# A change to a kernel

A Trainium2 kernel in raw Bass. Each change is traced through the code before it is run; then its result is given, and at the end why.

## The inputs

From the reference program:

~~~python
D_MODEL = 1024
BATCH = 1
SEQ = 256
DEPTH = 1
ATTN_HEADS = 8
ATTN_KV_GROUPS = 2
HEAD_DIM = 64
IDX_HEADS = 4
IDX_DIM = 64
TOPK_MAX = 256
Q_BLOCK = 128
NUM_BUCKETS = 32
MAX_DISTANCE = 128
HGRN_HEADS = 4
HGRN_DIM = 128
HGRN_CHUNK = 64
CONV_W = 512
CONV_K = 3
D_FF = 4 * D_MODEL
ATTN_W = ATTN_HEADS * HEAD_DIM
KV_W = ATTN_KV_GROUPS * HEAD_DIM
HGRN_W = HGRN_HEADS * HGRN_DIM
N_BRANCH = 3
EPS = 1e-6
SPLITS = (ATTN_W, KV_W, KV_W,
          IDX_HEADS * IDX_DIM, IDX_DIM, IDX_HEADS,
          HGRN_W, HGRN_W, HGRN_W, HGRN_W,
          CONV_W, CONV_W, CONV_W,
          N_BRANCH * D_MODEL)
D_IN_PROJ = sum(SPLITS)
DEPTH_2 = 2
CHUNK = 64
QBLOCK = 128
H_FOX = 8
H_CHK = 8
N_LEFT_CHUNKS = 8
BAND = (N_LEFT_CHUNKS + 1) * CHUNK
REL_CLIP = 256
N_REL = CHUNK - 1 + REL_CLIP + 1
FORGET_BIAS = 3.0
H_SB = 8
H_MLA = 8
Q_LORA = 384
KV_LORA = 256
NOPE_DIM = 64
ROPE_DIM = 32
V_DIM = 64
ROPE_THETA = 10000.0
D_FF_2 = 4 * D_MODEL
N_EVEN = (DEPTH_2 + 1) // 2
def setup_inputs(seed=0):
    out = dict(first_inputs(seed))
    for name, value in second_inputs(seed + 1).items():
        if name != "x":
            out[name + "_2"] = value
    return out
def setup_inputs(seed=0):
    import zlib
    import numpy as np
    out = dict(_drawn_inputs(seed))
    spreads = {}
    factors = {'q_norm_g': 8.0,
     'k_norm_g': 8.0,
     'hgrn_norm_g': 8.0,
     'ln_mlp_g': 3.003,
     'norm_mix_2': 2.672,
     'rel_bias_2': 4.986,
     'q_norm_2': 8.0,
     'kv_norm_2': 7.033}
    for name, (base, spread) in spreads.items():
        noise = np.random.default_rng([zlib.crc32(name.encode()), seed]).standard_normal(out[name].shape)
        drawn = base * np.exp(spread * noise) if base else spread * noise
        out[name] = __import__('jax').numpy.asarray(drawn.astype(out[name].dtype))
    for name, factor in factors.items():
        out[name] = (out[name] * factor).astype(out[name].dtype)
    return out
~~~

## The kernel

This version passes the check below. Parts that the changes do not touch are left out, as marked.

~~~python
from contextlib import ExitStack
import concourse.bass as bass
import numpy as np
from concourse import mybir
F32 = mybir.dt.float32
F32R = mybir.dt.float32r
I32 = mybir.dt.int32
ALU = mybir.AluOpType
ACT = mybir.ActivationFunctionType
AX = mybir.AxisListType
P = 128
S = 256
TT = S // P
D = 1024
KT = D // P
# ... lines 16 to 25 left out
HB = 32
# ... lines 27 to 69 left out
JOBS, UNITS = plan()
# ... lines 71 to 88 left out
def model(nc, stream, const, small, pos, relb, rb2, gfin, x_in, scratch, out):
    with ExitStack() as ctx:
# ... lines 91 to 93 left out
        def sem(name):
            if name not in sems:
                sems[name] = ctx.enter_context(nc.semaphore(name))
            return sems[name]
# ... lines 98 to 102 left out
        Y = [sb("y_hi", [P, 2, 4, S], F32R), sb("y_lo", [P, 2, 4, S], F32R)]
        Y8 = [y[:].rearrange("p a b c -> p (a b) c") for y in Y]
        cst = sb("cst", [P, N_CONST])
        sml = sb("sml", [P, N_SMALL])
        bm = sb("bm", [P, 8, 3 * P])
# ... lines 108 to 110 left out
        ps = ctx.enter_context(nc.psum_tensor("ps", [P, 8, 512], F32))
        W0, W1, W2, W3 = 4, 5, 6, 7
# ... lines 113 to 120 left out
        def c3(ap, **k):
            return ap.rearrange("p (a b) -> p a b", **k)
        def cs(col, n=P):
            return cst[:, col:col + n]
        hz = c3(area(1024, 0), a=4)
        hqf = c3(area(1024), a=4)
        hin = c3(area(1024), a=TT)
        hE = area(1024)
        hW = area(1024)
# ... lines 130 to 150 left out
        khT = c3(hz.rearrange("p a b -> p (a b)"), a=TT)
        ho = c3(hF, a=TT)
        up_e = cbT.rearrange("p a b -> p (a b)").rearrange("p (a b) -> p a b", a=TT)
        mixed = arena[:, 9 * 1024 + 512:9 * 1024 + 512 + 2048].rearrange("p (a b) -> p a b", a=TT)
# ... lines 155 to 158 left out
        ir0 = c3(hE[:, 0:512], a=4)
        ir1 = c3(hW, a=4)
# ... lines 161 to 163 left out
        y_tok = qraw
# ... lines 165 to 217 left out
        def last_unit(name):
            return JOBS[name]["u0"] + JOBS[name]["n"] - 1
        by_vector = ("fq", "fk", "bq", "bk", "sq", "sk")
        emptied = [n for n in JOBS if JOBS[n]["kind"] in "TF" and not n.startswith("wo") and n not in by_vector]
        count, evac_no = 0, {}
        for n in JOBS:
# ... lines 224 to 226 left out
            elif JOBS[n]["kind"] == "M":
                evac_no[n] = count
                count += NG
        pair_of, c = {}, 0
        for n in JOBS:
            pair_of[n] = c % 2
# ... lines 233 to 238 stand in the diff
        def _(sp):
            for t in range(TT):
                sp.dma_start(x[:, t, :], x_in[t * P:(t + 1) * P, :]).then_inc(sem(f"x_in{t}"), 16)
            sp.dma_start(cst[:, 0:P], const[:, 0:P]).then_inc(sem("id_in"), 16)
# ... lines 243 to 252 left out
            for u in range(RAW, JOBS["mlp0"]["u0"] + 60):
                load(u)
            sp.dma_start(Hank2, bass.AP(rb2.tensor, 0, [[1, P], [400, 8], [1, S]])).then_inc(sem("hank"), 16)
            for u in range(JOBS["mlp0"]["u0"] + 60, UNITS):
                load(u)
                if u == JOBS["mlp2"]["u0"] + 30:
# ... lines 259 to 264 left out
        def _(pe):
# ... lines 266 to 271 left out
            order = [n for n in JOBS]
            pairs = []
            for n in order:
                k = JOBS[n]["kind"]
# ... lines 276 to 282 left out
                    pairs += [((n, 0), None), ((n, 1), None)]
            idx = {n: i for i, (n, _) in enumerate(pairs)}
            def pair_free(key):
                i = idx[key]
# ... lines 287 to 293 stand in the diff
                    j["bank"] = pair_free(name)
                pe.wait_ge(sem("lo_done"), u + 1)
                b = j["bank"]
                if j["kind"] == "F":
                    o = ps[:, b + k // 2, (k % 2) * S:(k % 2 + 1) * S]
# ... lines 299 to 304 stand in the diff
                    kts = range(k * j["kpu"], min((k + 1) * j["kpu"], j["nkt"]))
                    for t in range(TT):
                        for kt in kts:
                            c = (kt - kts[0]) * w
# ... lines 309 to 314 stand in the diff
                return hT[0][:, kt, c], hT[1][:, kt, c]
            def y_of(slot):
                def f(kt, t):
                    c = slice(t * P, (t + 1) * P)
                    return Y[0][:, slot, kt, c], Y[1][:, slot, kt, c]
                return f
            def tr(o, i, n=P):
                return pe.transpose(o, i, cst[0:n, C_ID:C_ID + n])
            def turn_x(i, half):
                for b in (2 * half, 2 * half + 1):
                    for t in range(TT):
                        if b == 2 * half:
                            pe.wait_ge(sem("x_ok"), 4 * (i - 1) + TT * half + t + 1)
                        for k in (2 * b, 2 * b + 1):
# ... lines 329 to 334 stand in the diff
                for b in range(4):
                    for k in (2 * b, 2 * b + 1):
                        for t in range(TT):
                            m = tr(ps[:, W0 + b, (k % 2) * S + t * P:(k % 2) * S + (t + 1) * P],
# ... lines 339 to 342 left out
            def att_logits(a, n, q, k):
                t, h = divmod(n, 8)
# ... lines 345 to 348 left out
                pe.matmul(ps[:, W0 + n % 2, 0:w], q(h, t), k(h, w), start=True, stop=True).then_inc(sem("att_qk"), 1)
            def att_turn(a, n):
# ... lines 351 to 355 left out
                for kt in range(t + 1):
                    m = tr(ps[:, W2, kt * P:(kt + 1) * P], Pb[:, n % 2, kt * P:(kt + 1) * P])
                m.then_inc(sem("att_tr"), 1)
            def att_values(a, n, v):
                t, h = divmod(n, 8)
# ... lines 361 to 368 left out
            def att_step(a, n, q, k, v):
                if n == 0:
                    att_logits(a, 0, q, k)
                if n < 15:
                    att_logits(a, n + 1, q, k)
                att_turn(a, n)
                if n >= 1:
                    att_values(a, n - 1, v)
                if n == 15:
                    att_values(a, 15, v)
            def tok_to_feat(src):
                for b in range(2):
                    for k in (2 * b, 2 * b + 1):
                        for t in range(TT):
                            m = tr(ps[:, W0 + b, (k % 2) * S + t * P:(k % 2) * S + (t + 1) * P],
# ... lines 384 to 394 left out
            def hgrn(hd, stage):
                if stage == 0:
                    pe.wait_ge(sem("hg_f"), 1)
                    for t in range(TT):
                        c = slice(t * P, (t + 1) * P)
                        m = pe.matmul(ps[:, W0, c], c3(hW, a=4)[:, hd, c], c3(hF, a=4)[:, hd, c],
                                      start=True, stop=True)
                    m.then_inc(sem("hg_a"), 1)
                    for t in range(TT):
                        c = slice(t * P, (t + 1) * P)
                        m = tr(ps[:, W1, c], c3(hX, a=4)[:, hd, c])
                    m.then_inc(sem("hg_kt"), 1)
                elif stage == 1:
                    pe.wait_ge(sem("hg_i4"), hd + 1)
                    pe.wait_ge(sem("hg_ktc"), hd + 1)
                    for t in range(TT):
                        m = pe.matmul(ps[:, W2 if t == 0 else W1, :], khT[:, t, hd * P:(hd + 1) * P], i4[:, t, :],
                                      start=True, stop=True)
                        m.then_inc(sem("hg_u"), 1)
                else:
                    pe.wait_ge(sem("hg_am"), hd + 1)
                    if hd >= 1:
                        pe.wait_ge(sem("hg_oc"), hd)
                    for t in range(TT):
                        o = ps[:, W3, t * P:(t + 1) * P]
                        m = pe.matmul(o, hA[:, t, :], hin[:, t, hd * P:(hd + 1) * P], start=True, stop=True)
                        for b in range(P // HB):
                            n = t * (P // HB) + b
                            if n == 0:
                                continue
                            pe.wait_ge(sem("hg_s"), 7 * hd + n)
                            m = pe.matmul(ps[b * HB:(b + 1) * HB, W3, t * P:(t + 1) * P],
                                          c3(hE, a=4)[:, hd, n * HB:(n + 1) * HB], hS[:, n, :],
                                          start=False, stop=True, skip_group_check=True)
                    m.then_inc(sem("hg_o"), 1)
            seq = []
            for name in ("aq", "akv", "iqk", "hf", "hq", "hi", "cc", "ch", "cb", "hg"):
                seq += [(name, k, h_all) for k in range(JOBS[name]["n"])]
            for b, slot in ((2, 0), (1, 1), (0, 0)):
                for nm, X in ((f"g{b}0", h_all), (f"g{b}1", h_all), (f"u{b}0", y_of(slot)), (f"u{b}1", y_of(slot))):
                    seq += [(nm, k, X) for k in range(JOBS[nm]["n"])]
# ... lines 436 to 442 stand in the diff
                    pe.matmul(ps[0:8, W0, 0:384], stat[0:32, 232:240], cst[0:32, C_OH:C_OH + 384],
                              start=True, stop=True).then_inc(sem("t5_ps"), 1)
                if u == 9:
                    pe.wait_ge(sem("qk_n"), 1)
                    pe.wait_ge(sem("t5_row"), 1)
                    for t in range(TT):
                        m = tr(ps[:, W0, t * P:(t + 1) * P], kvw[:, t, 0:P])
                    for j in range(4):
                        for t in range(TT):
                            m = tr(ps[:, W1 + j // 2, (j % 2) * S + t * P:(j % 2) * S + (t + 1) * P],
                                   qraw[:, t, j * P:(j + 1) * P])
                    m.then_inc(sem("qk_tr"), 1)
                if u == 10:
                    pe.wait_ge(sem("evac"), evac_no["iqk"] + 1)
                    pe.wait_ge(sem("qk_T"), 1)
                    for t in range(TT):
                        w = P * (t + 1)
                        for h in range(4):
                            g = slice(64 * (h % 2), 64 * (h % 2) + 64)
                            o = ps[:, (W2 if t == 0 else W0) + h % 2, (h // 2) * w:(h // 2 + 1) * w]
                            m = pe.matmul(o, iqk[g, h // 2, t * P:(t + 1) * P], iqk[g, 2, 0:w], start=True, stop=True)
                        m.then_inc(sem("idx"), 1)
                if u == 22:
                    pe.wait_ge(sem("hank"), 16)
                    pe.wait_ge(sem("idx_r"), 2)
                    for g in range(4):
                        pe.matmul(ps[:, W0 + g, :], cs(C_FLIP), Hank[:, 2 * g:2 * g + 2, :],
                                  start=True, stop=True).then_inc(sem("bm_ps"), 1)
                if 24 <= u < 40:
# ... lines 472 to 498 stand in the diff
            def mlp(i):
                base = JOBS[f"mlp{i}"]["u0"]
                def up(g, u):
                    b = pair_free((f"mlp{i}", g))
                    for k in range(4):
                        pe.wait_ge(sem("lo_done"), u + k + 1)
                        o = ps[:, b + k // 2, (k % 2) * S:(k % 2 + 1) * S]
                        for kt in range(KT):
                            if g == 0 and k == 0 and kt % 2 == 0:
                                pe.wait_ge(sem("n_lo"), 4 * (2 * i + 1) + kt // 2 + 1)
                            m = three(o, wsl(u + k, kt * P, (kt + 1) * P), h_all(kt), kt == 0, kt == KT - 1)
                        m.then_inc(sem("used"), 1)
                def down(g, u):
                    pe.wait_ge(sem("m_lo"), NG * i + g + 1)
                    for k in range(4):
                        pe.wait_ge(sem("lo_done"), u + k + 1)
                        half = k // 2
                        for t in range(TT):
                            for q in range(2):
                                kt = 2 * (k % 2) + q
                                m = three(ps[:, W0 + TT * half + t, :], y_of(g % 2)(kt, t),
# ... lines 520 to 533 left out
            def out_unit(name, k):
                j = JOBS[name]
                u = j["u0"] + k
                kh, half, q = k // 4, (k // 2) % 2, k % 2
                if k in (0, 2):
                    j[half] = pair_free((name, half))
                pe.wait_ge(sem("lo_done"), u + 1)
                for t in range(TT):
                    for kk in range(2):
                        kt = 2 * q + kk
                        m = three(ps[:, j[half] + t, :], y_of(kh)(kt, t), wsl(u, kk * 512, (kk + 1) * 512),
# ... lines 545 to 552 left out
            def spread_rs(i):
                pe.wait_ge(sem("n_rs"), i)
                pe.wait_ge(sem("n_lo"), 8 * i + 4)
                for t in range(TT):
                    m = pe.matmul(ps[:, W3, t * P:(t + 1) * P], rs[:, t:t + 1].to_broadcast([P, P]), cs(C_ID),
# ... lines 558 to 566 left out
            seq = [(n, k) for n in ("fq", "fa", "fk", "fv", "bq", "bk", "bv") for k in range(JOBS[n]["n"])]
            for u, (name, k) in enumerate(seq):
                unit(name, k, h_all, 2 if u == 0 else None)
                if u == 1:
                    spread_rs(1)
                if u == 5:
                    pe.wait_ge(sem("fx_n"), 1)
                    pe.matmul(ps[:, W0, 0:8], cs(C_TRI), fa[:, 0, :], start=True, stop=True)
                    pe.matmul(ps[:, W0, 8:16], cs(C_ONE), fa[:, 0, :], start=True, stop=False)
                    pe.matmul(ps[:, W0, 8:16], cs(C_TRI), fa[:, 1, :], start=False, stop=True).then_inc(sem("fx_cn"), 1)
                for h in range(2 * (u - 6), 2 * (u - 5)) if 6 <= u < 10 else ():
# ... lines 578 to 580 left out
                    pe.matmul(ps[:, b, 0:S], fa[:, 0, h:h + 1].to_broadcast([P, P]), cst[:, C_TRI:C_TRI + S],
                              start=True, stop=True)
                    pe.matmul(ps[:, b, P:S], fa[:, 1, h:h + 1].to_broadcast([P, P]), cs(C_TRI),
                              start=False, stop=True, skip_group_check=True).then_inc(sem("fx_bc"), 1)
                if u == 11:
                    pe.wait_ge(sem("fx_bm"), 8)
                    pe.wait_ge(sem("hank"), 32)
                    for g in range(4):
                        pe.matmul(ps[:, W0 + g, :], cs(C_FLIP), Hank2[:, 2 * g:2 * g + 2, :],
# ... lines 590 to 658 left out
            for u, (name, k) in enumerate(seq):
                if name == "uq0" and k == 0:
                    pe.wait_ge(sem("la_lo"), 1)
                X = {"uq0": lat(0, 3), "uq1": lat(0, 3), "kn": lat(1, 2), "vn": lat(1, 2)}.get(name, h_all)
# ... lines 663 to 701 left out
        def _(act):
# ... lines 703 to 707 left out
            def hi(u):
# ... lines 709 to 713 left out
                act.activation(whi[:, u % RING, :], raw[:, u % RAW, :], ACT.Copy).then_inc(sem("hi_done"), 1)
            def evac(name, dst, func=ACT.Copy, scale=1.0, wait=None, rows=None):
                j = JOBS[name]
                b = 2 * pair_of[name]
                act.wait_ge(sem("used"), last_unit(name) + 1)
# ... lines 719 to 725 left out
                if rows is not None:
# ... lines 727 to 731 left out
            def hi_x(i, b):
                act.wait_ge(sem("n_tr"), 4 * i + b + 1)
                for k in (2 * b, 2 * b + 1):
                    m = act.activation(hT[0][:, k, :], ps[:, W0 + b, (k % 2) * S:(k % 2 + 1) * S], ACT.Copy,
                                       scale=sml[:, GAIN[i] + k:GAIN[i] + k + 1])
                m.then_inc(sem("n_hi"), 1)
            def squares(i, half):
                for t in range(TT):
                    c = TT * half + t
                    act.wait_ge(sem("x_ok"), 4 * (i - 1) + c + 1)
                    act.activation(junk, x[:, t, half * 512:(half + 1) * 512], ACT.Square,
                                   accum_out=ss[:, c:c + 1]).then_inc(sem("n_ss"), 1)
                    act.wait_ge(sem("n_ss"), TT + 4 * (i - 1) + c + 1)
            def norm(i, half):
                hi_x(i, 2 * half)
                hi_x(i, 2 * half + 1)
                squares(i, half)
# ... lines 749 to 752 left out
            def att_step(a, n):
                def exps(n):
                    N = 16 * a + n
                    w = P * (n // 8 + 1)
                    act.wait_ge(sem("att_nmx"), N + 1)
                    if n >= 2:
                        act.wait_ge(sem("att_tr"), N - 1)
                    act.activation(Pb[:, n % 2, 0:w], Lb[:, n % 2, 0:w], ACT.Exp, bias=nmx[:, n:n + 1],
                                   accum_out=sums[:, n:n + 1]).then_inc(sem("att_exp"), 1)
                def copy(n):
                    N = 16 * a + n
                    w = P * (n // 8 + 1)
                    act.wait_ge(sem("att_tr"), N + 1)
                    if n >= 2:
                        act.wait_ge(sem("att_pv"), N - 1)
                    act.activation(PTb[:, n % 2, 0:w], ps[:, W2, 0:w], ACT.Copy).then_inc(sem("att_ptc"), 1)
                exps(n)
                if n >= 1:
                    copy(n - 1)
                if n == 15:
                    copy(15)
            def y_hi(no, slot):
                act.wait_ge(sem("y_tr"), no + 1)
                for b in range(2):
                    m = act.activation(Y[0][:, slot, 2 * b:2 * b + 2, :], ps[:, W0 + b, :], ACT.Copy)
                m.then_inc(sem("y_hi"), 1)
# ... lines 779 to 790 left out
            L1 = {
                "aq": (qraw, ACT.Copy, 1.0, ()), "akv": (kvw, ACT.Copy, 1.0, ()), "iqk": (iqk, ACT.Copy, 1.0, ()),
                "hf": (hz, ACT.Copy, 1.0, ()), "hq": (hqf, ACT.Copy, 1.0, ()),
                "hi": (hin, ACT.Copy, 1.0, ()), "cc": (ccT, ACT.Copy, 1.0, ()), "ch": (chT, ACT.Copy, 1.0, ()),
                "cb": (cbT, ACT.Copy, 1.0, ()), "hg": (hgt, ACT.Copy, 1.0, ()),
            }
            for i, b in enumerate((2, 1, 0)):
                for half in range(2):
                    w = (("bm_ps", 4),) if i == 0 else (("mixed", 2 * i),)
                    L1[f"g{b}{half}"] = (gate[:, :, half * 512:(half + 1) * 512], ACT.Exp, -1.0, w)
                    no = 2 * i + half
# ... lines 802 to 809 stand in the diff
                        g = L1[ends[u]][0]
                        act.wait_ge(sem("evac"), evac_no[ends[u]] + 1)
                        link(act.activation(g, g, ACT.Ln, bias=bias1))
                        act.activation(g, g, ACT.Exp, scale=-1.0).then_inc(sem("g_ok"), 1)
                if u == 3:
                    act.wait_ge(sem("t5_ps"), 1)
                    act.activation(t5_row, ps[0:8, W0, 0:384], ACT.Copy).then_inc(sem("t5_row"), 1)
# ... lines 817 to 823 left out
                if u == 9:
                    act.wait_ge(sem("qk_tr"), 1)
                    act.activation(kTd, ps[:, W0, 0:S], ACT.Copy, scale=sml[:, G_K:G_K + 1])
                    act.activation(qTd, ps[:, W1:W1 + 2, :].rearrange("p a (b c) -> p (a b) c", b=2), ACT.Copy,
                                   scale=g8).then_inc(sem("qk_T"), 1)
                if u == 10:
                    for t in range(TT):
                        act.wait_ge(sem("idx"), t + 1)
# ... lines 832 to 853 stand in the diff
                                       ps[:, W1, 0:S].rearrange("p (a b) -> p a b", a=TT),
                                       ACT.Copy).then_inc(sem("hg_ktc"), 1)
                    if stage == 2:
                        act.wait_ge(sem("hg_o"), hd + 1)
# ... lines 858 to 880 stand in the diff
            def mlp(i):
                base = JOBS[f"mlp{i}"]["u0"]
                def up(g, u):
# ... lines 884 to 912 left out
            ends = {last_unit(n): n for n in L2}
            base = JOBS["fq"]["u0"]
            for u in range(25):
# ... lines 916 to 922 left out
                if 13 <= u < 25:
                    for n in range((u - 13) * 4 // 3, (u - 12) * 4 // 3):
                        att_step(1, n)
            y_hi(2, 0)
            for n in range(16):
                if n % 4 == 0:
                    hi(base + 25 + n // 4 + LEAD)
                att_step(2, n)
# ... lines 931 to 937 left out
            base = JOBS["sq"]["u0"]
            L3 = {"cq": cqt, "ckv": ckt, "sv": sv, "uq0": qtk[:, :, 0:512], "uq1": qtk[:, :, 512:768],
                  "kn": knt, "vn": vnt}
            ends = {last_unit(n): n for n in L3}
            n3 = JOBS["wob"]["u0"] - base
# ... lines 943 to 947 left out
            def sb_second(h):
                act.wait_ge(sem("sb_r"), h + 1)
                act.activation(sbt[:, h % 2, :], ps[:, W0 + h % 2, 0:384], ACT.Exp).then_inc(sem("sb_a"), 1)
                if h % 2:
                    act.wait_ge(sem("sb_v"), h + 1)
                    act.activation(Y[0][:, 0, h // 2, :], ps[:, W2 + (h // 2) % 2, 0:S],
                                   ACT.Copy).then_inc(sem("sb_hi"), 1)
# ... lines 955 to 977 left out
            for c, (dst, scale) in enumerate(((qTm, 96.0 ** -0.5), (qTm, 96.0 ** -0.5), (kTm, 1.0), (kTm, 1.0))):
                act.wait_ge(sem("ml_tr"), c + 1)
                h = 4 * (c % 2)
                act.activation(dst[0:96, h:h + 4, :], ps[0:96, W2:W2 + 2, :].rearrange("p a (b c) -> p (a b) c", b=2),
                               ACT.Copy, scale=scale).then_inc(sem("ml_T"), 1)
# ... lines 983 to 994 left out
        def _(pool):
# ... lines 996 to 1001 left out
            for hd in range(4):
                for t in range(TT):
                    if hd >= 1:
                        pool.wait_ge(sem("hg_u"), TT * hd)
# ... lines 1006 to 1010 left out
        def _(dve):
# ... lines 1012 to 1016 left out
            def lo(u):
# ... lines 1018 to 1020 left out
                dve.tensor_tensor(wlo[:, u % RING, :], raw[:, u % RAW, :], whi[:, u % RING, :].bitcast(F32),
                                  ALU.subtract).then_inc(sem("lo_done"), 1)
# ... lines 1023 to 1033 left out
            def lo_x(i, b):
                dve.wait_ge(sem("n_hi"), 4 * i + b + 1)
                for k in (2 * b, 2 * b + 1):
                    m = dve.scalar_tensor_tensor(hT[1][:, k, :], ps[:, W0 + b, (k % 2) * S:(k % 2 + 1) * S],
                                                 sml[:, GAIN[i] + k:GAIN[i] + k + 1],
                                                 hT[0][:, k, :].bitcast(F32), ALU.mult, ALU.subtract)
# ... lines 1040 to 1051 left out
            def evac_v(name, dst, scale):
                dve.wait_ge(sem("used"), last_unit(name) + 1)
                b = 2 * pair_of[name]
                dve.scalar_tensor_tensor(dst, ps[:, b:b + 2, :].rearrange("p a (b c) -> p (a b) c", b=2), scale,
                                         rsB.unsqueeze(1).to_broadcast([P, 4, S]), ALU.mult,
# ... lines 1057 to 1060 left out
            def att_step(a, n, bias):
                t, h = divmod(n, 8)
                N = 16 * a + n
                w = P * (t + 1)
                dve.wait_ge(sem("att_qk"), N + 1)
                if n >= 2:
                    dve.wait_ge(sem("att_exp"), N - 1)
                link(dve.tensor_tensor_reduce(Lb[:, n % 2, 0:w], ps[:, W0 + n % 2, 0:w], bias(h, t), 1.0, -3e38,
                                              ALU.add, ALU.max, mx[:, n:n + 1]))
                dve.tensor_scalar(nmx[:, n:n + 1], mx[:, n:n + 1], -1.0, None, ALU.mult).then_inc(sem("att_nmx"), 1)
            def att_close(a, t, y):
                N = 16 * a + 8 * t
                dve.wait_ge(sem("att_exp"), N + 8)
                link(dve.reciprocal(rsum[:, 8 * t:8 * t + 8], sums[:, 8 * t:8 * t + 8]))
                dve.wait_ge(sem("att_pv"), N + 8)
                i = dve.tensor_tensor(y[:, t, :].rearrange("p (a b) -> p a b", a=8),
                                      ps[:, W3, :].rearrange("p (a b) -> p a b", a=8),
                                      rsum[:, 8 * t:8 * t + 8].unsqueeze(2).to_broadcast([P, 8, 64]), ALU.mult)
                i.then_inc(sem("att_on"), 1)
            def y_lo(no, slot):
                dve.wait_ge(sem("y_hi"), no + 1)
                for b in range(2):
                    m = dve.tensor_tensor(Y[1][:, slot, 2 * b:2 * b + 2, :], ps[:, W0 + b, :].rearrange("p (a b) -> p a b", a=2),
                                          Y[0][:, slot, 2 * b:2 * b + 2, :].bitcast(F32), ALU.subtract)
# ... lines 1085 to 1103 left out
            def conv_tap(ct):
                c = ccT[:, ct, :]
                acc = chT[:, ct, :]
                w = sml[:, G_CONV + 3 * ct:G_CONV + 3 * ct + 3]
                link(dve.tensor_tensor(c, c, acc, ALU.mult))
                link(dve.tensor_scalar(acc, c, w[:, 2:3], None, ALU.mult))
                link(dve.scalar_tensor_tensor(acc[:, 1:S], c[:, 0:S - 1], w[:, 1:2], acc[:, 1:S], ALU.mult, ALU.add))
                link(dve.scalar_tensor_tensor(acc[:, 2:S], c[:, 0:S - 2], w[:, 0:1], acc[:, 2:S], ALU.mult, ALU.add))
                m = dve.tensor_tensor(cv_y[:, ct, :], cbT[:, ct, :], acc, ALU.mult)
                if ct == 3:
                    m.then_inc(sem("cv_y"), 1)
                else:
                    link(m)
            def flat(v):
                return v.rearrange("p a b -> p (a b)")
            def mix(no):
                half = no % 2
                m = mixed[:, :, half * 512:(half + 1) * 512]
                g = gate[:, :, half * 512:(half + 1) * 512]
                name = f"u{2 - no // 2}{half}"
                dve.wait_ge(sem("g_ok"), no + 1)
                dve.wait_ge(sem("evac"), evac_no[name] + 1)
                if no < 2:
                    dve.tensor_tensor(m, up_e, g, ALU.mult).then_inc(sem("mixed"), 1)
# ... lines 1128 to 1134 stand in the diff
                    link(dve.tensor_tensor(hE, flat(qraw), flat(qraw), ALU.mult))
                    link(dve.tensor_reduce(st20[:, 0:16], c3(hE, a=16), AX.X, ALU.add))
                    e4 = hE[:, 0:256].rearrange("p (a b c) -> p a b c", a=TT, b=2)
                    k4 = kvw[:, :, 0:P].rearrange("p a (b c) -> p a b c", b=2)
                    link(dve.tensor_tensor(e4, k4, k4, ALU.mult))
                    link(dve.tensor_reduce(st20[:, 16:20], c3(hE[:, 0:256], a=4), AX.X, ALU.add))
                    dve.tensor_scalar(nt20, st20, 1.0 / 64, EPS, ALU.mult, ALU.add).then_inc(sem("qk_v"), 1)
                if u == 8:
                    dve.wait_ge(sem("qk_r"), 1)
                    refine(rs20, nt20, st20)
                    q16 = flat(qraw).rearrange("p (a b) -> p a b", a=16)
                    dve.tensor_tensor(q16, q16, rs20[:, 0:16].unsqueeze(2).to_broadcast([P, 16, 64]), ALU.mult)
                    k4 = kvw[:, :, 0:P].rearrange("p a (b c) -> p a b c", b=2)
                    r4 = rs20[:, 16:20].rearrange("p (a b) -> p a b", a=TT).unsqueeze(3).to_broadcast([P, TT, 2, 64])
# ... lines 1149 to 1167 left out
                if u == 22:
                    for g in range(4):
                        dve.wait_ge(sem("bm_ps"), g + 1)
                        b2 = ps[:, W0 + g, :].rearrange("p (a b) -> p a b", a=2)
                        dve.tensor_tensor(bm[:, 2 * g:2 * g + 2, 0:P], b2[:, :, P:S],
                                          imask[:, 0:P].unsqueeze(1).to_broadcast([P, 2, P]), ALU.add)
                        m = dve.tensor_tensor(bm[:, 2 * g:2 * g + 2, P:3 * P], b2,
# ... lines 1175 to 1215 stand in the diff
                            dve.wait_ge(sem("hg_o"), hd)
                        for t in range(TT):
                            m = dve.copy_predicated(hA[:, t, :], cs(C_BD).bitcast(I32), ps[:, W0, t * P:(t + 1) * P])
                        m.then_inc(sem("hg_am"), 1)
                    if stage == 1:
                        for n in range(7):
                            b = W2 if n < 4 else W1
                            if n % 4 == 0:
                                dve.wait_ge(sem("hg_u"), TT * hd + n // 4 + 1)
                            src = ps[:, b, (n % 4) * P:(n % 4 + 1) * P]
                            if n == 0:
                                m = dve.tensor_copy(hS[:, 1, :], src)
                            else:
                                m = dve.scalar_tensor_tensor(hS[:, n + 1, :], hS[:, n, :], hdT[:, 8 * hd + n:8 * hd + n + 1],
# ... lines 1230 to 1240 stand in the diff
                    dve.tensor_scalar(nt20[:, 0:8], st20[:, 0:8], 1.0 / P, EPS, ALU.mult, ALU.add).then_inc(sem("hg_v"), 1)
                if u == 48:
# ... lines 1243 to 1262 stand in the diff
                if u == 62:
# ... lines 1264 to 1275 stand in the diff
                        dve.wait_ge(sem("acc"), 2 * r + half + 1)
                    else:
                        dve.wait_ge(sem("used"), last + 1)
                    v = x[:, t, half * 512:(half + 1) * 512]
                    if rows:
                        m = dve.scalar_tensor_tensor(v, ps[:, bank + t, :], rs[:, t:t + 1], v, ALU.mult, ALU.add)
                    else:
                        m = dve.tensor_tensor(v, v, ps[:, bank + t, :], ALU.add)
# ... lines 1284 to 1289 stand in the diff
                    lo_x(1, 0)
                    lo_x(1, 1)
            residual(0, 1, 2 * pair_of["wo1"], last_unit("wo1"))
            lo_x(1, 2)
            lo_x(1, 3)
            stats(1)
            def mlp(i):
                base = JOBS[f"mlp{i}"]["u0"]
                def up(g):
# ... lines 1299 to 1305 left out
                    dve.tensor_tensor(Y[1][:, g % 2, :, :], c3(sqr, a=4), Y[0][:, g % 2, :, :].bitcast(F32),
                                      ALU.subtract).then_inc(sem("m_lo"), 1)
                g = 0
                for k in range(NG * 8):
# ... lines 1310 to 1315 left out
                    elif k == NG * 8 - 3:
                        residual(2 * i + 1, 0, W0, base + k, True)
# ... lines 1318 to 1326 left out
            base = JOBS["fq"]["u0"]
            causal = (cs(C_CM), cst[:, C_Z:C_Z + S])
            chunked = (cs(C_CK), cst[:, C_Z2:C_Z2 + S])
            for u in range(25):
# ... lines 1331 to 1335 left out
                if u == 4:
                    dve.wait_ge(sem("evac"), evac_no["fa"] + 1)
                    link(dve.tensor_tensor(fa, fa, sml[:, G_BF:G_BF + 8].unsqueeze(1).to_broadcast([P, TT, 8]), ALU.add))
                    f = flat(fa)
# ... lines 1340 to 1342 left out
                if u == 5:
                    dve.wait_ge(sem("fx_cn"), 1)
                    link(dve.tensor_copy(cnq, ps[:, W0, 0:16]))
                for h in range(2 * (u - 6), 2 * (u - 5)) if 6 <= u < 10 else ():
                    b = W1 + h % 2
                    dve.wait_ge(sem("fx_bc"), h + 1)
                    dve.scalar_tensor_tensor(bm[:, h, 0:P], ps[:, b, 0:P], cnq[:, h:h + 1], causal[0],
                                             ALU.subtract, ALU.add)
                    dve.scalar_tensor_tensor(bm[:, h, P:3 * P], ps[:, b, 0:S], cnq[:, 8 + h:9 + h], causal[1],
                                             ALU.subtract, ALU.add).then_inc(sem("fx_bm"), 1)
                if u == 11:
                    dve.wait_ge(sem("fx_bm"), 8)
                    for g in range(4):
                        dve.wait_ge(sem("bm_ps"), 4 + g + 1)
                        b2 = ps[:, W0 + g, :].rearrange("p (a b) -> p a b", a=2)
                        dve.tensor_tensor(bm2[:, 2 * g:2 * g + 2, 0:P], b2[:, :, P:S],
                                          chunked[0].unsqueeze(1).to_broadcast([P, 2, P]), ALU.add)
                        m = dve.tensor_tensor(bm2[:, 2 * g:2 * g + 2, P:3 * P], b2,
                                              chunked[1].unsqueeze(1).to_broadcast([P, 2, S]), ALU.add)
                    m.then_inc(sem("bm_ok"), 1)
                    dve.wait_ge(sem("bm_ok"), 2)
                if 13 <= u < 25:
                    for n in range((u - 13) * 4 // 3, (u - 12) * 4 // 3):
                        att_step(1, n, lambda h, t: bm[:, h, 0:P] if t == 0 else bm[:, h, P:3 * P])
                        if n == 9:
                            att_close(1, 0, y2)
            att_close(1, 1, y2)
            y_lo(2, 0)
            for n in range(16):
                if n % 4 == 0:
                    lo(base + 25 + n // 4 + LEAD)
                att_step(2, n, lambda h, t: bm2[:, h, 0:P] if t == 0 else bm2[:, h, P:3 * P])
                if n == 9:
                    att_close(2, 0, y2)
            att_close(2, 1, y2)
            y_lo(3, 1)
            def close_out(name, r):
                p0, u0 = 2 * pair_of[name], JOBS[name]["u0"]
# ... lines 1381 to 1395 left out
            def sb_first(h):
# ... lines 1397 to 1399 left out
                dve.tensor_scalar(sbt[:, h % 2, :], ps[:, W0 + h % 2, 0:384], 30.0, None, ALU.min).then_inc(sem("sb_m"), 1)
# ... lines 1401 to 1404 left out
            def sb_split(p):
                dve.wait_ge(sem("sb_hi"), p + 1)
                dve.tensor_tensor(Y[1][:, 0, p, :], ps[:, W2 + p % 2, 0:S], Y[0][:, 0, p, :].bitcast(F32),
                                  ALU.subtract).then_inc(sem("sb_lo"), 1)
# ... lines 1409 to 1622 left out
~~~

## The check

Each version is built for the chip and then run in the instruction-level simulator with its race detector on. The run must end, and the outputs must be finite and agree with the reference within bounds. A version can fail by a data race, a semaphore race, a deadlock, NaN or inf, wrong values, a read of memory that it has not written, or a refusal by the build. The simulator fills memory that was never written with NaN and refuses most reads of bytes that still belong to an earlier tile.

## Change 1, to the kernel above

~~~diff
--- before.py
+++ after.py
@@ -233,6 +233,7 @@
             c += {"M": NG, "O": 2}.get(JOBS[n]["kind"], 1)
         la_at = [(2 * pair_of["cq"] + k // 2, (k % 2) * S) for k in range(3)]
         la_at += [(2 * pair_of["ckv"], k * S) for k in range(2)]
+        MIX_LAST = last_unit("u01")
         NORMS = ("n_mix", "n_mlp0", "n_ab", "n_mlp1", "n_cd", "n_mlp2")
         GAIN = (G_MIX, G_MLP, G_N2, G_M2, G_N2 + 8, G_M2 + 8)
         @block.sync
@@ -287,7 +288,7 @@
                 if i >= 2 and pairs[i - 2][1] is not None:
                     pe.wait_ge(sem(pairs[i - 2][1][0]), pairs[i - 2][1][1])
                 return 2 * (i % 2)
-            def unit(name, k, X, after=None):
+            def unit(name, k, X, after=None, mid=None):
                 j = JOBS[name]
                 u = j["u0"] + k
                 if k == 0:
@@ -299,6 +300,8 @@
                     for kt in range(KT):
                         if after is not None and kt % 2 == 0:
                             pe.wait_ge(sem("n_lo"), 4 * after + kt // 2 + 1)
+                        if mid is not None and kt == KT // 2:
+                            mid()
                         m = three(o, wsl(u, kt * P, (kt + 1) * P), X(kt), kt == 0, kt == KT - 1)
                 else:
                     w = j["cols"]
@@ -309,6 +312,8 @@
                             m = three(ps[:, b + t, 0:w], X(kt, t), wsl(u, c, c + w), kt == 0, kt == j["nkt"] - 1)
                         if name in ("wo0", "wo1") and k == j["n"] - 1 and t == 0:
                             m.then_inc(sem("acc"), 1)
+                        if mid is not None and t == 0:
+                            mid()
                 m.then_inc(sem("used"), 1)
             def h_all(kt, t=None):
                 c = slice(0, S) if t is None else slice(t * P, (t + 1) * P)
@@ -329,6 +334,14 @@
                             m = tr(ps[:, W0 + b, (k % 2) * S + t * P:(k % 2) * S + (t + 1) * P],
                                    x[:, t, k * P:(k + 1) * P])
                     m.then_inc(sem("n_tr"), 1)
+            def turn_mixed(half):
+                pe.wait_ge(sem("mixed"), 5 + half)
+                for b in (2 * half, 2 * half + 1):
+                    for k in (2 * b, 2 * b + 1):
+                        for t in range(TT):
+                            m = tr(ps[:, W0 + b, (k % 2) * S + t * P:(k % 2) * S + (t + 1) * P],
+                                   mixed[:, t, k * P:(k + 1) * P])
+                    m.then_inc(sem("mx_tr"), 1)
             def norm(i):
                 for t in range(TT):
                     pe.wait_ge(sem("n_x"), TT * i + t + 1)
@@ -436,7 +449,7 @@
             for u, (name, k, X) in enumerate(seq):
                 if name in ("u20", "u10", "u00") and k == 0:
                     pe.wait_ge(sem("y_lo"), {"u20": 1, "u10": 3, "u00": 3}[name])
-                unit(name, k, X)
+                unit(name, k, X, mid=(lambda: turn_mixed(0)) if u == MIX_LAST else None)
                 if u == 3:
                     pe.wait_ge(sem("c_in"), 16)
                     pe.wait_ge(sem("relb_in"), 16)
@@ -472,27 +485,22 @@
                     if u == 24:
                         pe.wait_ge(sem("bm_ok"), 1)
                     att_step(0, u - 24, dsa_q, dsa_k, dsa_v)
-                if 42 <= u < 54:
-                    if u == 42:
+                if 40 <= u < 52:
+                    if u == 40:
                         pe.wait_ge(sem("att_on"), 2)
-                    hgrn((u - 42) // 3, (u - 42) % 3)
-                if u == 54:
+                    hgrn((u - 40) // 3, (u - 40) % 3)
+                if u == 52:
                     tok_to_feat(y_tok)
-                if u == 57:
+                if u == 55:
                     pe.wait_ge(sem("hg_y"), 1)
                     pe.wait_ge(sem("y_lo"), 2)
                     tok_to_feat(ho)
-            pe.wait_ge(sem("mixed"), 6)
-            for b in range(4):
-                for k in (2 * b, 2 * b + 1):
-                    for t in range(TT):
-                        m = tr(ps[:, W0 + b, (k % 2) * S + t * P:(k % 2) * S + (t + 1) * P],
-                               mixed[:, t, k * P:(k + 1) * P])
-                m.then_inc(sem("mx_tr"), 1)
-            pe.wait_ge(sem("mx_lo"), 4)
             for name in ("wo0", "wo1"):
                 for k in range(4):
-                    unit(name, k, lambda kt, t: (Y8[0][:, kt, t * P:(t + 1) * P], Y8[1][:, kt, t * P:(t + 1) * P]))
+                    if name == "wo0" and k % 2 == 0:
+                        pe.wait_ge(sem("mx_lo"), k + 2)
+                    unit(name, k, lambda kt, t: (Y8[0][:, kt, t * P:(t + 1) * P], Y8[1][:, kt, t * P:(t + 1) * P]),
+                         mid=(lambda: turn_mixed(1)) if (name, k) == ("wo0", 1) else None)
                     if name == "wo1" and k == 0:
                         turn_x(1, 0)
             turn_x(1, 1)
@@ -802,8 +810,16 @@
                     w = (("cv_y", 1),) if no == 0 else (("mixed", no),)
                     L1[f"u{b}{half}"] = (up_e, ACT.Copy, 1.0, w)
             ends = {last_unit(n): n for n in L1}
+            def hi_mixed(b):
+                act.wait_ge(sem("mx_tr"), b + 1)
+                act.activation(Y8[0][:, 2 * b:2 * b + 2, :], ps[:, W0 + b, :], ACT.Copy).then_inc(sem("mx_hi"), 1)
             for u in range(JOBS["wo0"]["u0"]):
+                if 24 <= u < 40:
+                    att_step(0, u - 24)
                 hi(u + LEAD)
+                if u == MIX_LAST:
+                    hi_mixed(0)
+                    hi_mixed(1)
                 if u in ends:
                     evac(ends[u], *L1[ends[u]])
                     if ends[u][0] == "g":
@@ -832,22 +848,22 @@
                         b, w = (W2, P) if t == 0 else (W0, S)
                         act.activation((ir0 if t == 0 else ir1).rearrange("p (a b) c -> p a (b c)", a=2),
                                        ps[:, b:b + 2, 0:2 * w], ACT.Relu).then_inc(sem("idx_r"), 1)
-                if 24 <= u < 40:
-                    att_step(0, u - 24)
-                if u == 40:
+                if u == 27:
                     act.wait_ge(sem("hg_e1"), 1)
                     link(act.activation(hE, hE, ACT.Exp))
                     act.activation(hE, hE, ACT.Ln, bias=bias1).then_inc(sem("hg_ln"), 1)
-                if u == 41:
+                if u == 33:
                     act.wait_ge(sem("hg_c"), 1)
                     link(act.activation(hz, hz, ACT.Exp, scale=-1.0))
                     act.activation(hF, hW, ACT.Exp, scale=-1.0)
+                if u == 34:
                     link(act.activation(hdT, c3(hE, a=32)[:, :, HB - 1], ACT.Exp, scale=-1.0))
                     link(act.activation(hW, hW, ACT.Exp))
+                if u == 35:
                     act.activation(hE, hE, ACT.Exp, scale=-1.0)
                     act.activation(hX, hX, ACT.Exp, scale=-1.0).then_inc(sem("hg_e2"), 1)
-                if 42 <= u < 54:
-                    hd, stage = divmod(u - 42, 3)
+                if 40 <= u < 52:
+                    hd, stage = divmod(u - 40, 3)
                     if stage == 0:
                         act.wait_ge(sem("hg_kt"), hd + 1)
                         act.activation(khT[:, :, hd * P:(hd + 1) * P],
@@ -858,23 +874,23 @@
                         act.activation(o_all[:, :, hd * P:(hd + 1) * P],
                                        ps[:, W3, 0:S].rearrange("p (a b) -> p a b", a=TT),
                                        ACT.Copy).then_inc(sem("hg_oc"), 1)
-                if u == 54:
+                if u == 52:
                     link(act.activation(hE, hgt.rearrange("p a b -> p (a b)"), ACT.Exp, scale=-1.0))
                     link(act.activation(hE, hE, ACT.Ln, bias=bias1))
                     act.activation(hE, hE, ACT.Exp, scale=-1.0).then_inc(sem("hg_sg"), 1)
                     rsqrt(rs20[:, 0:8], nt20[:, 0:8], "hg_v", 1, "hg_r")
-                if u == 54:
+                if u == 52:
                     y_hi(0, 0)
-                if u == 57:
+                if u == 55:
                     y_hi(1, 1)
-                if u == 44:
+                if u == 42:
                     act.wait_ge(sem("cv_y"), 1)
                     act.activation(Y[0][:, 0, :, :], cv_y, ACT.Copy).then_inc(sem("cv_hi"), 1)
-            for b in range(4):
-                act.wait_ge(sem("mx_tr"), b + 1)
-                act.activation(Y8[0][:, 2 * b:2 * b + 2, :], ps[:, W0 + b, :], ACT.Copy).then_inc(sem("mx_hi"), 1)
             for u in range(JOBS["wo0"]["u0"], JOBS["mlp0"]["u0"]):
                 hi(u + LEAD)
+                if u == JOBS["wo0"]["u0"] + 1:
+                    hi_mixed(2)
+                    hi_mixed(3)
                 if u == JOBS["wo1"]["u0"]:
                     norm(1, 0)
             norm(1, 1)
@@ -1128,7 +1144,18 @@
                 else:
                     link(dve.tensor_tensor(up_t, up_e, g, ALU.mult))
                     dve.tensor_tensor(m, m, up_t, ALU.add).then_inc(sem("mixed"), 1)
+            def lo_mixed(b):
+                dve.wait_ge(sem("mx_hi"), b + 1)
+                dve.tensor_tensor(Y8[1][:, 2 * b:2 * b + 2, :], ps[:, W0 + b, :].rearrange("p (a b) -> p a b", a=2),
+                                  Y8[0][:, 2 * b:2 * b + 2, :].bitcast(F32), ALU.subtract).then_inc(sem("mx_lo"), 1)
+            c32 = c3(hE, a=32)
             for u in range(JOBS["wo0"]["u0"]):
+                if 24 <= u < 40:
+                    att_step(0, u - 24, lambda h, t: bm[:, h, 0:P] if t == 0 else bm[:, h, P:3 * P])
+                    if u == 33:
+                        att_close(0, 0, y_tok)
+                if u == 40:
+                    att_close(0, 1, y_tok)
                 lo(u + LEAD)
                 if u == 7:
                     dve.wait_ge(sem("evac"), evac_no["akv"] + 1)
@@ -1175,41 +1202,40 @@
                                               imask[:, P:3 * P].unsqueeze(1).to_broadcast([P, 2, S]), ALU.add)
                     m.then_inc(sem("bm_ok"), 1)
                     dve.wait_ge(sem("bm_ok"), 1)
-                if 24 <= u < 40:
-                    att_step(0, u - 24, lambda h, t: bm[:, h, 0:P] if t == 0 else bm[:, h, P:3 * P])
-                    if u == 33:
-                        att_close(0, 0, y_tok)
-                if u in (34, 36, 38, 40):
-                    if u == 34:
+                if 38 <= u < 42:
+                    if u == 38:
                         dve.wait_ge(sem("evac"), evac_no["cb"] + 1)
-                    conv_tap((u - 34) // 2)
-                if u == 39:
+                    conv_tap(u - 38)
+                if u == 26:
                     dve.wait_ge(sem("evac"), evac_no["hq"] + 1)
                     dve.tensor_scalar(hE, flat(hz), -1.0, 30.0, ALU.mult, ALU.min).then_inc(sem("hg_e1"), 1)
-                if u == 40:
-                    att_close(0, 1, y_tok)
+                if u == 28:
                     dve.wait_ge(sem("hg_ln"), 1)
                     link(dve.scalar_tensor_tensor(hW, flat(hz), -1.0, hE, ALU.mult, ALU.max))
+                if u == 29:
+                    dve.tensor_tensor(flat(hz), flat(hz), hW, ALU.add)
+                if u == 30:
                     dve.wait_ge(sem("pl_c"), 1)
-                    dve.tensor_tensor(flat(hz), flat(hz), hW, ALU.add)
                     for hd in range(4):
                         m = dve.tensor_tensor_scan(hE[:, hd * S:(hd + 1) * S], hMask, hW[:, hd * S:(hd + 1) * S], 0.0,
                                                    ALU.mult, ALU.add)
                     link(m)
-                    c32 = c3(hE, a=32)
+                if u == 31:
                     mid = c32[:, :, HB // 2 - 1:HB // 2].to_broadcast([P, 32, HB])
-                    end = c32[:, :, HB - 1:HB].to_broadcast([P, 32, HB])
                     link(dve.tensor_tensor(c3(hW, a=32), c32, mid, ALU.subtract))
                     link(dve.tensor_scalar(hW, hW, 85.0, -85.0, ALU.min, ALU.max))
+                if u == 32:
+                    end = c32[:, :, HB - 1:HB].to_broadcast([P, 32, HB])
                     dve.tensor_tensor(c3(hX, a=32), end, c32, ALU.subtract).then_inc(sem("hg_c"), 1)
-                if u == 41:
+                if u == 36:
                     dve.wait_ge(sem("hg_e2"), 1)
                     dve.tensor_tensor(hF, hF, flat(hqf), ALU.mult)
                     dve.tensor_tensor(hE, hE, flat(hqf), ALU.mult)
+                if u == 37:
                     dve.tensor_tensor(hW, hW, flat(hz), ALU.mult)
                     dve.tensor_tensor(hX, hX, flat(hz), ALU.mult).then_inc(sem("hg_f"), 1)
-                if 42 <= u < 54:
-                    hd, stage = divmod(u - 42, 3)
+                if 40 <= u < 52:
+                    hd, stage = divmod(u - 40, 3)
                     if stage == 0:
                         dve.wait_ge(sem("hg_a"), hd + 1)
                         if hd >= 1:
@@ -1230,11 +1256,11 @@
                                                              src, ALU.mult, ALU.add)
                             m.then_inc(sem("hg_s"), 1)
                             dve.wait_ge(sem("hg_s"), 7 * hd + n + 1)
-                if u == 45:
+                if u == 43:
                     dve.wait_ge(sem("cv_hi"), 1)
                     dve.tensor_tensor(Y[1][:, 0, :, :], cv_y, Y[0][:, 0, :, :].bitcast(F32),
                                       ALU.subtract).then_inc(sem("y_lo"), 1)
-                if u == 53:
+                if u == 51:
                     dve.wait_ge(sem("hg_oc"), 4)
                     link(dve.tensor_tensor(hX, flat(o_all), flat(o_all), ALU.mult))
                     link(dve.tensor_reduce(st20[:, 0:8], c3(hX, a=8), AX.X, ALU.add))
@@ -1243,20 +1269,20 @@
                     mix(0)
                 if u == 50:
                     mix(1)
-                if u == 54:
+                if u == 52:
                     y_lo(0, 0)
                     dve.wait_ge(sem("hg_sg"), 1)
                     link(dve.tensor_tensor(hE, hE, flat(hgt), ALU.mult))
                     dve.wait_ge(sem("hg_r"), 1)
                     refine(rs20[:, 0:8], nt20[:, 0:8], st20[:, 0:8])
-                if u == 55:
+                if u == 53:
                     e8 = c3(hE, a=8)
                     o8 = flat(o_all).rearrange("p (a b) -> p a b", a=8)
                     link(dve.tensor_tensor(e8, e8, sml[:, G_H:G_H + P].unsqueeze(1).to_broadcast([P, 8, P]), ALU.mult))
                     link(dve.tensor_tensor(e8, e8, rs20[:, 0:8].unsqueeze(2).to_broadcast([P, 8, P]), ALU.mult))
-                if u == 56:
+                if u == 54:
                     dve.tensor_tensor(hF, flat(o_all), hE, ALU.mult).then_inc(sem("hg_y"), 1)
-                if u == 57:
+                if u == 55:
                     y_lo(1, 1)
                 if u == 60:
                     mix(2)
@@ -1264,12 +1290,10 @@
                     mix(3)
                 if u == 72:
                     mix(4)
-                if u == 73:
+                if u == MIX_LAST:
+                    lo_mixed(0)
+                    lo_mixed(1)
                     mix(5)
-            for b in range(4):
-                dve.wait_ge(sem("mx_hi"), b + 1)
-                dve.tensor_tensor(Y8[1][:, 2 * b:2 * b + 2, :], ps[:, W0 + b, :].rearrange("p (a b) -> p a b", a=2),
-                                  Y8[0][:, 2 * b:2 * b + 2, :].bitcast(F32), ALU.subtract).then_inc(sem("mx_lo"), 1)
             def residual(r, half, bank, last, rows=False):
                 for t in range(TT):
                     if t == 0:
@@ -1284,6 +1308,9 @@
                     m.then_inc(sem("x_ok"), 1)
             for u in range(JOBS["wo0"]["u0"], JOBS["mlp0"]["u0"]):
                 lo(u + LEAD)
+                if u == JOBS["wo0"]["u0"] + 1:
+                    lo_mixed(2)
+                    lo_mixed(3)
                 if u == last_unit("wo0"):
                     residual(0, 0, 2 * pair_of["wo0"], u)
                 if u == JOBS["wo1"]["u0"]:
~~~

### Trace

1. The diff, in order.
 - `MIX_LAST = last_unit("u01")` is added.
 - `unit` gains `mid`: it is called at `kt == KT // 2` for kind F, or after the `t == 0` matmuls for the other kinds.
 - `turn_mixed(half)` waits `mixed` at 5 or 6, transposes four k blocks into banks W0, W1 or W2, W3, and increments `mx_tr` twice.
 - PE's hgrn range moves from 42..53 to 40..51, and the two `tok_to_feat` calls move to 52 and 55. The closing transpose loop is removed. wo0 waits `mx_lo` at 2 (k=0) and 4 (k=2).
 - ACT: `hi_mixed` is added, run at `MIX_LAST` (b 0, 1) and at wo0+1 (b 2, 3). `att_step` moves to the head of the iteration, and the gate preparation spreads over 27 and 33..35.
 - DVE: `lo_mixed` is added, attention moves to the head, conv taps go to 38..41, the scan work to 26..37, and the tail moves two units earlier.

2. Unit numbers. With aq 4 units and akv and iqk 6 together (which fits `mix(4)` at 72 and old `mix(5)` at 73), hf is 10-13, hq 14-17, hi 18-21, cc 22-25, ch 26-29, cb 30-33, hg 34-37. Each gate/up group after that has 12 units: 38-49, 50-61, 62-73. So u00 is 70, 71, u01 is 72, 73 and `MIX_LAST` is 73.

3. Does moving attention to the head deadlock? Trip u=24: DVE `att_step(0)` waits `att_qk` 1, issued by PE after unit 24, whose `lo` was issued LEAD iterations earlier. Trip u=33: `att_close(0, 0)` waits `att_pv` 8, from `att_values(7)` inside PE `att_step(8)` at u=32. Last: u=40 `att_close(0, 1)` waits counts of 16, from PE at u=39. Every producer is at or before the same trip, and nothing loops.

4. Gate chain. DVE u=26 writes hE and raises `hg_e1` after the `hq` evacuation (u=17). ACT u=27 raises `hg_ln`; DVE u=28 takes it and writes hW with a link. u=29 updates hz and u=30 scans hW into hE with a link. u=31 makes hW from hE, linked twice; u=32 writes hX and raises `hg_c`. ACT u=33 waits it and 35 raises `hg_e2`; DVE 36 and 37 finish with `hg_f`. The order of operations equals the old one, with attention steps in between. Whether hW, hX or hF share arena bytes with Lb, Pb or PTb is decided by left-out lines, so that point stays open.

5. hgrn at 40. PE waits `att_on` 2 before the first use of W0. DVE's `att_close(0, 1)` has then seen `att_pv` 16, so W0 to W3 are drained. khT overlays hz: ACT writes it after `hg_kt`, which follows `hg_f`, and `hg_f` is raised by the last DVE operation reading hz. That closes.

6. Convolution. The last tap at u=41 raises `cv_y`. ACT at u=42 waits it and raises `cv_hi`; DVE at u=43 raises `y_lo` to 1; PE needs that at unit 46. `y_hi(0, 0)` at 52 overwrites slot 0 after `y_tr` 1, issued on PE behind units 46-49, and the Trainium skill's TensorE page says matmuls start and complete in program order. So slot 0 is free there.

7. Tail counts. `y_lo(0, 0)` at 52 gives `y_lo` 2 and `y_lo(1, 1)` at 55 gives 3; units 58 and 70 ask for 3. `hg_y` comes at DVE 54, and PE asks for it after unit 55. Fine.

8. `turn_mixed(0)` inside unit 73. It waits `mixed` 5, raised by `mix(4)` at DVE u=72. Half 0 of `mixed` takes mixes 0, 2 and 4, so it is complete. `mix(5)` writes only columns 512:1024, disjoint from blocks 0..3. Banks W0 and W1 were last read by `y_lo(1, 1)`, which is behind `y_lo` 3 on PE. Sound on the source and bank side.

9. What does `hi_mixed` write, and who still reads it? `Y8 = y[:].rearrange("p a b c -> p (a b) c")` makes Y8 index 0..3 slot 0 and 4..7 slot 1. `hi_mixed(0)` writes `Y8[0][:, 0:2, :]` and `hi_mixed(1)` writes `Y8[0][:, 2:4, :]`: all of slot 0's hi half, all 256 tokens. PE's sequence is `for b, slot in ((2, 0), (1, 1), (0, 0))`, so u00 and u01 read slot 0.

10. Unit 73 by hand. It is a token-layout job (up_e is `[P, TT, 512]`, and `y_of`'s function takes t). With 1024-column units and 512 columns, kpu is 2, so k=1 has kts 2, 3. Trip t=0: matmuls read `Y[0][:, 0, 2:4, 0:128]` and the lo half. Then `if mid is not None and t == 0: mid()` issues eight transposes, with `mx_tr` reaching 1 and then 2. Trip t=1 then reads `Y[0][:, 0, 2:4, 128:256]` and `Y[1]` likewise, before `m.then_inc(sem("used"), 1)`.

11. Is ACT held until t=1 is read? `hi_mixed(1)` waits only `act.wait_ge(sem("mx_tr"), b + 1)`, that is `mx_tr` 2, raised by the last transpose, which stands before the t=1 matmuls in the PE queue. Earlier ACT waits at this trip are `hi(73 + LEAD)`, where a ring release likely does not require unit 73 itself. The evacuation of u01, which waits `used` 74, comes after `hi_mixed`. So nothing orders the ACT write of slot 0 kt 2, 3 behind the PE reads of the same bytes.

12. The lo half has the same gap. `lo_mixed(1)` waits `mx_hi` 2, which follows only the ACT write, then writes `Y8[1][:, 2:4, :]`, also read by the t=1 matmuls. In the removed code the transposes stood after the whole of unit 73, and in-order completion on TensorE covered the overlay. The split moved the signal ahead of half of the reads.

13. The second half for comparison. `turn_mixed(1)` in wo0 k=1 waits `mixed` 6, reached after evacuation of u01 with no cycle. `hi_mixed(2)` and `(3)` write Y8 4..7, slot 1, last read by u10 and u11 at 58-61, so no clash. wo0 k=0 and k=1 read Y8 0..3 behind `mx_lo` 2; k=2 waits 4. `turn_x(1, 0)` reuses W0 and W1 after `mx_lo` 2. These close.

14. Weighing. No deadlock appears in the printed waits. The slot 0 overwrite has no ordering on any schedule: ACT and DVE write Y slot 0, kt 2 and 3, tokens 128..255, while the t=1 matmuls of unit 73 may still read them. The values could also go wrong, but the detector meets the unordered pair first. The forecast is a data race.

Verdict before the run: it fails with a data race (chance of passing: 4 in 100).

### Result

The version failed with a data race.

~~~text
RaceCondition: Single-core race (core 0)
WRITE(y_hi) without proper synchronization with prior op READ(y_hi) which is PE instruction #1359, but this WRITE is only synchronized with PE instructions through #1357.
Prior Instruction I-2323 :  PE Matmult out=[dt.float32@ps_set+1536:[[4096, 128], [1, 512]]] in=[dt.float32r@wlo_set+1024:[[8192, 128], [1, 512]], dt.float32r@y_hi_set+640:[[2048, 128], [1, 128]]] start_tensor_calc=False stop_tensor_calc=False tile_size=(128, 128) tile_position=(0, 0) 
Current Instruction I-8549 : ACT Activation wait:S[mx_tr]>=2 out=[dt.float32r@y_hi_set+512:[[2048, 128], [1, 512]]] in=[dt.float32@ps_set+2560:[[4096, 128], [1, 512]], 0, 1, 0] func=ActivationFunctionType.Copy  update:S[mx_hi]++1
~~~

## Trying a fix

Step 11 found this fault. ACT's write at `y_hi_set+512`, after `mx_tr` 2, covers PE #1359's read at +640 (kt 2, t=1), past the ordered #1357. The repair tried here counts unit 73's last matmul; waiting `used` also orders step 12's lo write through `mx_hi`.

~~~diff
--- before.py
+++ after.py
@@ -819,4 +819,5 @@
                 hi(u + LEAD)
                 if u == MIX_LAST:
+                    act.wait_ge(sem("used"), MIX_LAST + 1)
                     hi_mixed(0)
                     hi_mixed(1)
~~~

`used` 74 is raised by the last matmul of unit 73, behind every read of slot 0. The evacuation of u01 already waits this count, and unit 73 needs only `mixed` 5, raised a trip earlier by `mix(4)`, so no cycle appears. wo0 still waits `mx_lo` 2. The remaining risk is a second fault in the later overlap with wo0 or in left-out arena sharing; the printed waits there close. Chance of passing: 87 in 100.

The patched version passed the check.

The pass confirms that waiting for `used` 74 closes the reported overwrite; the patched version was not run on a chip. It cures the fault, but gives up overlapping the first-half copies with the `t == 1` matmuls. Holding `hi_mixed(0)` too seems more order than needed: by step 10, unit 73 reads kt 2 and 3. "needs only `mixed` 5" is false: `unit` also waits `lo_done`, here 74.

## Why change 1 failed

The deciding rule comes from the code and the message: some increment that the writer waits for must stand behind another engine's last read of the bytes that it overwrites. Before the change the transposes followed all of `u01` and waited `mixed` 6, which `mix(5)` raises only after `u01` is evacuated. The Trainium skill's overview calls unsynchronised concurrent access a real hazard, so a chip could also read overwritten values (not run).

The trace in hindsight. Steps 9 to 11 decided it, and they hold. Step 12's lo-half gap is not in the message; in the patched version that write is ordered through `mx_hi`, behind the same wait for `used`. Step 11's ring argument rested on left-out lines of `hi`, and the message settles the outcome: the write is synchronised only through #1357. Step 4's open question of shared arena bytes is settled only as far as the simulator goes, by the patched version, which keeps that schedule and passes. Step 3 is false in one detail: of the two counts of 16 that `att_close(0, 1)` waits for, only `att_pv` comes from PE; `att_exp` comes from ACT, also at u=39, so its conclusion stands.

To carry over. When a signalling block is moved into the middle of a unit, list the operands that the unit reads after that point and check whether the consumers released by the signal overwrite any of them, also through another view of the same buffer, with no other wait that orders the write behind those reads.
